# A change to a kernel

A Trainium2 kernel in raw Bass. Each change is traced through the code before it is run; then its result is given, and at the end why.

## The inputs

From the reference program:

~~~python
D_MODEL = 1024
BATCH = 1
SEQ = 1024
DEPTH = 2
CHUNK = 64
N_MIXERS = 2
N_A_LAYERS = (DEPTH + 1) // 2
N_B_LAYERS = DEPTH // 2
RMS_EPS = 1e-6
A_HEAD_DIM = 128
A_HEADS = D_MODEL // A_HEAD_DIM
A_SUB = 16
A_NSUB = CHUNK // A_SUB
B_HEAD_DIM = 64
B_Q_HEADS = D_MODEL // B_HEAD_DIM
B_KV_HEADS = 2
B_GROUP = B_Q_HEADS // B_KV_HEADS
B_KV_WIDTH = B_KV_HEADS * B_HEAD_DIM
WINDOW = 128
WINDOW_CHUNKS = WINDOW // CHUNK
B_IN_WIDTH = D_MODEL + 2 * B_KV_WIDTH + D_MODEL
kernel_name = "hybrid_hgrn2_swa_sink_alibi_sandwich"
_drawn_inputs = setup_inputs
def setup_inputs(seed: int = 0) -> dict:
    key = jax.random.key(seed)
    ks = jax.random.split(key, 12)
    s = D_MODEL ** -0.5
    return {
        "x": jax.random.normal(ks[0], (BATCH, SEQ, D_MODEL), jnp.float32),
        "norm_pre": 1.0 + 0.02 * jax.random.normal(ks[1], (DEPTH, D_MODEL), jnp.float32),
        "norm_post": 1.0 + 0.02 * jax.random.normal(ks[2], (DEPTH, D_MODEL), jnp.float32),
        "a_w_in": s * jax.random.normal(ks[3], (N_A_LAYERS, D_MODEL, 4 * D_MODEL), jnp.float32),
        "a_lb_logits": 0.5 * jax.random.normal(ks[4], (N_A_LAYERS, D_MODEL), jnp.float32),
        "a_norm": 1.0 + 0.02 * jax.random.normal(ks[5], (N_A_LAYERS, D_MODEL), jnp.float32),
        "a_w_out": s * jax.random.normal(ks[6], (N_A_LAYERS, D_MODEL, D_MODEL), jnp.float32),
        "b_w_in": s * jax.random.normal(ks[7], (N_B_LAYERS, D_MODEL, B_IN_WIDTH), jnp.float32),
        "b_sinks": 0.5 * jax.random.normal(ks[8], (N_B_LAYERS, B_Q_HEADS), jnp.float32),
        "b_w_out": s * jax.random.normal(ks[9], (N_B_LAYERS, D_MODEL, D_MODEL), jnp.float32),
    }
def setup_inputs(seed=0):
    import zlib
    import numpy as np
    out = dict(_drawn_inputs(seed))
    spreads = {}
    factors = {'a_norm': 2.851, 'b_sinks': 3.059}
    for name, (base, spread) in spreads.items():
        noise = np.random.default_rng([zlib.crc32(name.encode()), seed]).standard_normal(out[name].shape)
        drawn = base * np.exp(spread * noise) if base else spread * noise
        out[name] = __import__('jax').numpy.asarray(drawn.astype(out[name].dtype))
    for name, factor in factors.items():
        out[name] = (out[name] * factor).astype(out[name].dtype)
    return out
~~~

## The kernel

This version passes the check below. Parts that the changes do not touch are left out, as marked.

~~~python
from collections import namedtuple
import numpy as np
import concourse.bass as bass
from concourse import mybir
F32 = mybir.dt.float32
F32R = mybir.dt.float32r
I32 = mybir.dt.int32
ALU = mybir.AluOpType
ACT = mybir.ActivationFunctionType
AX_X = mybir.AxisListType.X
P = 128
D = 1024
T = 1024
KB = D // P
X_SLOTS = 4
TB = T // P
HALF = 512
EPS = 1e-6
CHUNK = 64
NCH = T // CHUNK
NPAIR = NCH // 2
SUB = 16
HEADS = D // P
A_BLOCKS = 4
A_COLUMN = (D, 0, 3 * D, 2 * D)
DH = 64
KV = 2
NJ = 4
B_KV_BLOCKS = 2
GATE_COLUMN = D + 2 * KV * DH
MASKED = -1.0e30
FIRST_A = 0
FIRST_B = FIRST_A + A_BLOCKS * HEADS
EARLY = (HEADS - 1, 2 * (NJ - 1))
BLK_B = A_BLOCKS * HEADS
BLK_END = BLK_B + B_KV_BLOCKS + 4 * NJ
def build(nc, x, norm_pre, norm_post, a_w_in, a_lb_logits, a_norm, a_w_out, b_w_in, b_sinks,
# ... lines 38 to 40 left out
    def sb(name, shape, dt=F32, offset=None):
        size = int(np.prod(shape[1:])) * 4
        if offset is None:
            offset = at[0]
            at[0] += (size + 31) // 32 * 32
        return nc.alloc_sbuf_tensor_at(name, shape, dt, offset=offset)
    KIB = 1024
# ... lines 48 to 72 left out
    def zoned(zone):
        off = [zone]
        def take(name, shape, dt=F32):
            t = sb(name, shape, dt, offset=off[0])
            off[0] += int(np.prod(shape[1:])) * 4
            return t
        return take
    z = zoned(zone1)
    hA_hi, hA_lo = z("hA_hi", [P, KB, T], F32R), z("hA_lo", [P, KB, T], F32R)
# ... lines 82 to 117 left out
    hB_hi, hB_lo = z("hB_hi", [P, KB, T], F32R), z("hB_lo", [P, KB, T], F32R)
# ... lines 119 to 128 left out
    ps = nc.alloc_psum_tensor("ps", [P, 8, HALF], F32)
    proj_ps = [ps[:, 0:2, :], ps[:, 2:4, :]]
    mix_ps = [ps[:, 4:6, :], ps[:, 6:8, :]]
    def flat(ap):
        return ap.rearrange("p a b -> p (a b)")
# ... lines 134 to 156 left out
    S = namedtuple("Semaphores", names)(*(nc.alloc_semaphore(n) for n in names))
# ... lines 158 to 162 left out
    resid_loaded = (S.resid_loaded0, S.resid_loaded1)
    def low_part(layer, m):
        return (S.out_w_odd_lo if m % 2 else S.out_w_even_lo), 4 * layer + m // 2 + 1
    def out_part(w, m):
        half, k = m // 4, m % 4 * 2
        return w[:, k:k + 2, half * HALF:(half + 1) * HALF]
    def first(value):
        return isinstance(value, int) and value == 0
    def row_tile(dram, t):
        return dram[0, ds(t * P, P), :].rearrange("p (k n) -> p k n", k=KB)
    def mixed_tile(t):
        return mixed[:, :, ds(t * P, P)]
    def gain_row(gains, layer):
        return gains[layer, :].partition_broadcast(P)
    def chunks(buf):
        return buf[:].rearrange("p (n c) -> p n c", c=CHUNK)
    def by_chunk(banks):
        return flat(banks).rearrange("p (n c) -> p n c", c=CHUNK)
    def halves(buf):
        return buf[:].rearrange("p (r e c) -> p r e c", e=2, c=CHUNK)
    def subs(buf):
        return buf[:].rearrange("p (n c) -> p n c", c=SUB)
    mix_flat = [flat(m) for m in mix_ps]
    with nc.Block() as block:
# ... lines 187 to 190 left out
            def load(slot, source, n):
                if not (isinstance(n, int) and n < 2):
                    sp.wait_ge(raw_loaded[slot], 16)
                    sp.wait_ge(S.lo_ready, n - 1)
                sp.dma_start(w_raw[:, slot], source).then_inc(raw_loaded[slot], 16)
            def a_head(h, first_block=0):
                for j in range(first_block, A_BLOCKS):
                    column = h * P + A_COLUMN[j]
                    if not first(h):
                        column = sp.snap(column)
                    load(j % 2, a_cols[:, :, ds(column, P)], h * A_BLOCKS + (FIRST_A + j))
# ... lines 202 to 211 left out
            def load_x(t):
                sp.dma_start(x_in[:, t], x[0, t * P:(t + 1) * P, :]).then_inc(x_in_loaded[t], 16)
# ... lines 214 to 232 left out
        def _(pool):
# ... lines 234 to 250 left out
            def low_weights(layer, raw, w_hi, w_lo):
                for m in range(1, KB, 2):
                    pool.wait_ge(S.out_w_hi, KB * layer + m + 1)
                    pool.tensor_tensor(out_part(w_lo, m), out_part(raw, m), out_part(w_hi, m).bitcast(F32),
                                       ALU.subtract).then_inc(S.out_w_odd_lo, 1)
            low_weights(0, woA_raw, woA_hi, woA_lo)
            pool.wait_ge(S.mixed_ready, HEADS)
            pool.dma_start(gain_post[:], gain_row(norm_post, 0)).then_inc(S.gains_loaded, 16)
            pool.dma_start(gain_pre[:], gain_row(norm_pre, 1)).then_inc(S.gains_loaded, 16)
            def load_resid(source, layer, t, slot):
                pool.wait_ge(S.mix_lo_ready, t + (TB * layer + 1))
                pool.dma_start(mixed_tile(t), row_tile(source, t)).then_inc(resid_loaded[slot], 16)
            def store(target, layer, t, stored):
                pool.wait_ge(S.x1_ready, t + (TB * layer + 1))
                pool.dma_start(row_tile(target, t), mixed_tile(t)).then_inc(stored, 16)
            for slot in range(2):
                load_resid(x, 0, slot, slot)
            with pool.Fori(1, TB // 2) as i:
                for slot in range(2):
                    load_resid(x, 0, i * 2 + slot, slot)
                    store(x1_store, 0, i * 2 + (slot - 2), S.resid_stored)
            for t in range(TB - 2, TB):
                store(x1_store, 0, t, S.resid_stored)
            pool.wait_ge(S.out_tile_done, TB)
            pool.memset(q_even[:], 0.0).then_inc(S.zeroB_set, 1)
            pool.memset(q_odd[:], 0.0).then_inc(S.zeroB_set, 1)
# ... lines 277 to 321 left out
        def _(pe):
            def turn(src, dst):
                for k in range(KB):
                    last = pe.transpose(dst[:, k * P:(k + 1) * P], src[:, k * P:(k + 1) * P], ident[:])
                return last
            def three_pass(dst, w_hi, w_lo, v_hi, v_lo, start, stop):
                pe.matmul(dst, w_hi, v_hi, start=start, stop=False)
                pe.matmul(dst, w_lo, v_hi, start=False, stop=False)
                return pe.matmul(dst, w_hi, v_lo, start=False, stop=stop)
            def project(slot, half, h_hi, h_lo, rows=range(KB)):
                toks = slice(half * HALF, (half + 1) * HALF)
                for k in rows:
                    last = three_pass(proj_ps[slot][:, half, :], split_hi[:, slot, k, :], split_lo[:, slot, k, :],
                                      h_hi[:, k, toks], h_lo[:, k, toks], k == 0, k == KB - 1)
                return last
            pe.wait_ge(S.ident_loaded, 16)
            def turn_in(t):
                pe.wait_ge(S.in_scaled, t + 1)
                turn(x_scaled[:, t % 2], mix_flat[t % 2]).then_inc(S.in_turned, 1)
            for t in range(TB // 2 + 1):
                turn_in(t)
            for j in range(2):
                pe.wait_ge(S.lo_ready, j + 1)
                pe.wait_ge(S.in_lo_ready, TB // 2)
                project(j, 0, hA_hi, hA_lo)
                for t in ((TB // 2 + 1, TB // 2 + 2), (TB - 1,))[j]:
                    turn_in(t)
            pe.wait_ge(S.in_lo_ready, TB)
            for j in range(2):
                project(j, 1, hA_hi, hA_lo).then_inc(S.block_done, 1)
            pe.wait_ge(S.ones_set, 1)
            pe.wait_ge(S.zeros_set, 4)
            def turn_values(p):
                pe.wait_ge(S.val_ready, p + 1)
                turn(val, mix_flat[0]).then_inc(S.val_turned, 1)
            def turn_keys(p):
                pe.wait_ge(S.k_dec_ready, p + 1)
                turn(k_dec, mix_flat[1]).then_inc(S.k_dec_turned, 1)
            def level(k, q, dst, done):
                for r in range(NPAIR):
                    last = pe.matmul(dst[:, r * P:(r + 1) * P], flat(k[:])[:, r * P:(r + 1) * P],
                                     flat(q[:])[:, r * P:(r + 1) * P], start=True, stop=True)
                last.then_inc(done, 1)
            def level3(p):
                pe.wait_ge(S.q3_ready, p + 1)
                pe.wait_ge(S.k3_ready, p + 1)
                pe.wait_ge(S.val_tok_ready, p + 1)
                level(k3, q3, mix_flat[0], S.level3_done)
            def updates(p):
                pe.wait_ge(S.val_tok_ready, p + 1)
                pe.wait_ge(S.k_dec_tok_ready, p + 1)
                for r in range(NPAIR - 1):
                    cols = slice(r * P, (r + 1) * P)
                    last = pe.matmul(mix_flat[1][:, cols], k_dec[:, cols], val[:, cols], start=True, stop=True)
                last.then_inc(S.update_done, 1)
            def level2(p):
                pe.wait_ge(S.k2_ready, p + 1)
                pe.wait_ge(S.level3_kept, p + 1)
                level(k2, q3, mix_flat[0], S.level2_done)
            def level1(p):
                pe.wait_ge(S.k1_ready, p + 1)
                pe.wait_ge(S.q1_ready, p + 1)
                pe.wait_ge(S.state_step, p * (NPAIR - 1) + (NPAIR - 1))
                level(k1, q1, mix_flat[1], S.level1_done)
            def level0(p):
                pe.wait_ge(S.k_dec_a_ready, p + 1)
                pe.wait_ge(S.q_dec_b_ready, p + 1)
                pe.wait_ge(S.level2_kept, p + 1)
                for r in range(NPAIR):
                    last = pe.matmul(mix_ps[0][0:CHUNK, 0, r * CHUNK:(r + 1) * CHUNK], k_dec_a[:, r, :],
                                     q_dec_b[:, r, :], start=True, stop=True)
                last.then_inc(S.level0_done, 1)
            def outputs(p):
                pe.wait_ge(S.level1_kept, p + 1)
                pe.wait_ge(S.level0_kept, p + 1)
                pe.wait_ge(S.q_dec_ready, p + 1)
                for r in range(NPAIR):
                    cols = slice(r * P, (r + 1) * P)
                    last = pe.matmul(mix_flat[1][:, cols], val[:, cols], scores[:, r, :], start=True, stop=r == 0)
                    if r:
                        last = pe.matmul(mix_flat[1][:, cols], state[:, r - 1, :], q_dec[:, cols],
                                         start=False, stop=True)
                last.then_inc(S.o_done, 1)
            def means(p):
                pe.wait_ge(S.o_squared, p + 1)
                for half in range(2):
                    last = pe.matmul(mix_ps[0][:, half, :], ones[:], rstd[:, half * HALF:(half + 1) * HALF],
                                     start=True, stop=True)
                last.then_inc(S.mean_done, 1)
# ... lines 411 to 432 left out
            last_head = HEADS - 1
            def early(t, half, *rows):
                early_rows(0, t, half, range(*rows))
            def out_rows(layer, slot, half, rows):
                w_hi, w_lo = ((woA_hi, woA_lo), (woB_hi, woB_lo))[layer]
                cols = slice(half * HALF, (half + 1) * HALF)
                for k in rows:
                    last = three_pass(proj_ps[slot][:, half, :], split_hi[:, slot, k, :], split_lo[:, slot, k, :],
                                      w_hi[:, k, cols], w_lo[:, k, cols], k == 0, k == KB - 1)
                return last
            def early_rows(layer, t, half, rows):
                if rows[0] == 0 and half == 0:
                    pe.wait_ge(S.early_lo_ready, 2 * layer + t + 1)
                    banks = (((S.gate_ready, HEADS),), ((S.val_ready, HEADS),),
                             ((S.q_even_ready, 2 * NJ - 1), (S.q_odd_ready, 2 * NJ - 1)),
                             ((S.q_even_ready, 2 * NJ), (S.q_odd_ready, 2 * NJ)))[2 * layer + t]
                    for sem, value in banks:
                        pe.wait_ge(sem, value)
                for k in rows:
                    if t == 0 and k % 2 == 0:
                        pe.wait_ge(*low_part(layer, half * 4 + k // 2))
                    out_rows(layer, t, half, range(k, k + 1))
            def out_tile(layer, t, slot):
                pe.wait_ge(S.mix_lo_ready, t + (TB * layer + 1))
                pe.wait_ge(S.y_scaled, t + (TB * layer - 1))
                for half in range(2):
                    last = out_rows(layer, slot, half, range(KB))
                last.then_inc(S.out_tile_done, 1)
            def turn_h(t, slot):
                pe.wait_ge(S.h_scaled, t + 1)
                turn(y_norm[:, slot], mix_flat[slot]).then_inc(S.h_turned, 1)
            turn_values(last_head)
            turn_keys(last_head)
            early(0, 0, 0, 3)
            level3(last_head)
            updates(last_head)
            early(0, 0, 3, EARLY[0])
            level2(last_head)
            early(0, 1, 0, 3)
            level1(last_head)
            early(0, 1, 3, 6)
            level0(last_head)
            early(1, 0, 0, 3)
            outputs(last_head)
            early(0, 1, 6, EARLY[0])
            early(1, 0, 3, 5)
            means(last_head)
            early(1, 0, 5, EARLY[0])
            early(1, 1, 0, 4)
            pe.wait_ge(S.mix_lo_ready, 1)
            for half in range(2):
                last = out_rows(0, 0, half, range(EARLY[0], KB))
            last.then_inc(S.out_tile_done, 1)
            pe.wait_ge(S.mix_lo_ready, 2)
            out_rows(0, 1, 0, range(EARLY[0], KB))
            out_rows(0, 1, 1, range(4, KB)).then_inc(S.out_tile_done, 1)
            with pe.Fori(1, TB // 2) as i:
                for slot in range(2):
                    out_tile(0, i * 2 + slot, slot)
                    turn_h(i * 2 + (slot - 2), slot)
            turn_h(TB - 2, 0)
            pe.wait_ge(S.lo_ready, FIRST_B + 1)
            pe.wait_ge(S.y_scaled, TB - 1)
            pe.wait_ge(S.h_lo_ready, TB // 2)
            project(0, 0, hB_hi, hB_lo)
            pe.wait_ge(S.lo_ready, FIRST_B + 2)
            pe.wait_ge(S.y_scaled, TB)
            project(1, 0, hB_hi, hB_lo)
            turn_h(TB - 1, 1)
            pe.wait_ge(S.h_lo_ready, TB)
            for slot in range(2):
                project(slot, 1, hB_hi, hB_lo).then_inc(S.block_done, 1)
            def logits_of(p, c):
                if c == 0:
                    pe.wait_ge(S.q_even_ready, p * 2 + 2)
                    pe.wait_ge(S.q_odd_ready, p * 2 + 2)
                    pe.wait_ge(S.k_band_ready, p + 1)
                else:
                    pe.wait_ge(S.biased, p * 4 + c)
                for n in range(4):
                    for e, q in enumerate((q_even, q_odd)):
                        col = (2 * n + e) * P
                        last = pe.matmul(mix_flat[0][:, col:col + P], q[:, 4 * c + n].rearrange("p b q -> p (b q)"),
                                         k_band[:, 4 * c + n, :],
                                         start=True, stop=True)
                last.then_inc(S.logits_done, 1)
            def turn_probs(p, c):
                pe.wait_ge(S.probs_ready, p * 4 + (c + 1))
                if c:
                    pe.wait_ge(S.o_ready, p * 4 + c)
                src = logits[:, c % 2].rearrange("p n e k -> p (n e k)")
                turn(src, mix_flat[1]).then_inc(S.probs_turned, 1)
            def values_of(p, c):
                pe.wait_ge(S.probs_t_ready, p * 4 + (c + 1))
                if c == 0:
                    pe.wait_ge(S.v_band_ready, p + 1)
                for n in range(4):
                    for e in range(2):
                        last = pe.matmul(mix_ps[1][e * DH:(e + 1) * DH, 0, n * P:(n + 1) * P],
                                         v_band[:, 4 * c + n, :], probs_t[:, n, e, :], start=True, stop=True)
                last.then_inc(S.pv_done, 1)
            def turn_v(p):
                pe.wait_ge(S.v_raw_ready, 1)
                turn(v_raw, mix_flat[1]).then_inc(S.v_turned, 1)
            def attn(*steps):
                return tuple((lambda p, f=f, c=c: f(p, c)) for f, c in steps)
# ... lines 539 to 542 left out
            def step_projections(i, between):
                for j in range(4):
# ... lines 545 to 553 left out
                    for quarter in range(4):
                        rows = range(quarter % 2 * (KB // 2), (quarter % 2 + 1) * (KB // 2))
                        last = project(j % 2, quarter // 2, hB_hi, hB_lo, rows)
                        if quarter == 3:
                            last.then_inc(S.block_done, 1)
                        elif quarter == 1 and j == 3:
                            last.then_inc(S.last_half, 1)
                        for step in between[4 * j + quarter]:
# ... lines 562 to 567 left out
            logits_of(p, 1)
            early_rows(1, 0, 0, range(EARLY[1]))
            turn_probs(p, 0)
            logits_of(p, 2)
            early_rows(1, 0, 1, range(EARLY[1]))
            values_of(p, 0)
            turn_probs(p, 1)
            logits_of(p, 3)
            early_rows(1, 1, 0, range(EARLY[1]))
            values_of(p, 1)
            turn_probs(p, 2)
            pe.wait_ge(S.mix_lo_ready, TB + 1)
            for half in range(2):
                pe.wait_ge(*low_part(1, half * 4 + 3))
                last = out_rows(1, 0, half, range(EARLY[1], KB))
            last.then_inc(S.out_tile_done, 1)
            values_of(p, 2)
            pe.wait_ge(S.mix_lo_ready, TB + 2)
            out_rows(1, 1, 0, range(EARLY[1], KB))
            turn_probs(p, 3)
            out_rows(1, 1, 1, range(KB)).then_inc(S.out_tile_done, 1)
            values_of(p, 3)
            with pe.Fori(1, TB // 2) as i:
                out_tile(1, i * 2, 0)
                out_tile(1, i * 2 + 1, 1)
        @block.scalar
        def _(act):
            def exp_and_log():
                nc.scalar.preload_act_table_set("natural_log_exp_and_others")
            def inverse_rms(source, junk, col, squared, logged, ready, n, loaded):
# ... lines 598 to 607 left out
            def split_block(n, slot, free):
                act.wait_ge(raw_loaded[slot], (n - slot) * 8 + 16)
                if free is not None:
                    act.wait_ge(*free)
                nc.scalar.copy(split_hi[:, slot], w_raw[:, slot]).then_inc(S.hi_ready, 1)
            def split_out_weights(layer, m, raw, w_hi):
                act.wait_ge(out_w_loaded[m], 16 * layer + 16)
                nc.scalar.copy(out_part(w_hi, m), out_part(raw, m)).then_inc(S.out_w_hi, 1)
            def norm_in(t):
                loaded = [(x_in_loaded[t], 16)]
                if t >= 2:
                    loaded.append((S.in_turned, t - 1))
                inverse_rms(x_in[:, t % X_SLOTS], x_scaled[:, t % 2], t % 2, S.in_squared, S.in_logged,
                            S.in_rms_ready, t + 1, loaded)
            def high_in(t):
                act.wait_ge(S.in_turned, t + 1)
                nc.scalar.copy(hA_hi[:, :, ds(t * P, P)], mix_flat[t % 2].rearrange("p (k n) -> p k n", k=KB))\
                    .then_inc(S.in_hi_ready, 1)
# ... lines 626 to 637 left out
            nc.scalar.activation(log1mlb_col[:], lb_col[:], ACT.Ln, scale=-1.0, bias=one_col[:])\
                .then_inc(S.bound_logged, 1)
            def value_buffer(p):
                act.wait_ge(S.block_done, p * A_BLOCKS + A_BLOCKS)
                nc.scalar.copy(val[:], flat(proj_ps[1])).then_inc(S.val_ready, 1)
            def values_by_token(p):
                act.wait_ge(S.val_turned, p + 1)
                nc.scalar.copy(val[:], mix_flat[0]).then_inc(S.val_tok_ready, 1)
            def keys_by_token(p):
                act.wait_ge(S.k_dec_turned, p + 1)
                nc.scalar.copy(k_dec[:], mix_flat[1]).then_inc(S.k_dec_tok_ready, 1)
# ... lines 649 to 667 left out
            def silu_query(h):
                act.wait_ge(S.block_done, h * A_BLOCKS + 2)
                if not first(h):
                    act.wait_ge(S.q_dec_ready, h)
                nc.scalar.activation(silu_q[:], flat(proj_ps[1]), ACT.Silu).then_inc(S.silu_q_ready, 1)
            def silu_gate(h):
                act.wait_ge(S.block_done, h * A_BLOCKS + 3)
                nc.scalar.activation(mixed[:, ds(h, 1), :].rearrange("p a n -> p (a n)"), flat(proj_ps[0]),
                                     ACT.Silu).then_inc(S.gate_ready, 1)
            def decays_near(h):
                act.wait_ge(S.d3_ready, h + 1)
                act.wait_ge(S.k_gate_ready, h + 1)
                nc.scalar.activation(tmp2[:], tmp1[:], ACT.Exp).then_inc(S.e3q_ready, 1)
                nc.scalar.activation(tmp1[:], tmp1[:], ACT.Exp, scale=-1.0).then_inc(S.e3k_ready, 1)
                act.wait_ge(S.d21_ready, h + 1)
                nc.scalar.activation(tmp3[:], tmp3[:], ACT.Exp).then_inc(S.e21_ready, 1)
# ... lines 684 to 695 left out
            def keep_level0(p):
                act.wait_ge(S.level1_kept, p + 1)
                act.wait_ge(S.level0_done, p + 1)
                nc.scalar.copy(scores[0:CHUNK, :, CHUNK:P],
                               mix_ps[0][0:CHUNK, 0, :].rearrange("p (r c) -> p r c", c=CHUNK))\
                    .then_inc(S.level0_kept, 1)
            def square_output(p):
                act.wait_ge(S.o_done, p + 1)
                nc.scalar.activation(rstd[:], mix_flat[1], ACT.Square).then_inc(S.o_squared, 1)
            def inverse_head_rms(p):
                act.wait_ge(S.mean_done, p + 1)
                nc.scalar.activation(rstd[:], mix_flat[0], ACT.Ln, bias=eps_col[:]).then_inc(S.mean_logged, 1)
                act.wait_ge(S.mean_logged, p + 1)
                nc.scalar.activation(rstd[:], rstd[:], ACT.Exp, scale=-0.5).then_inc(S.rstd_ready, 1)
            def head(h, previous, following):
                def next_block(j):
                    n = h * A_BLOCKS + j
                    split_block(n, j % 2, (S.block_done, n - 1) if not (first(h) and j < 2) else None)
# ... lines 714 to 739 left out
            last = HEADS - 1
            def weights_a(*ms):
                for m in ms:
                    split_out_weights(0, m, woA_raw, woA_hi)
            def split_early(layer, t, free):
                for sem, value in free:
                    act.wait_ge(sem, value)
                rows = slice(0, EARLY[layer])
                nc.scalar.copy(split_hi[:, t, rows], mixed_tile(t)[:, rows]).then_inc(S.early_hi_ready, 1)
            def split_late(layer, t, done):
                act.wait_ge(*done)
                rows = slice(EARLY[layer], KB)
                nc.scalar.copy(split_hi[:, t, rows], mixed_tile(t)[:, rows]).then_inc(S.mix_hi_ready, 1)
            weights_a(0, 1)
            split_early(0, 0, ((S.mixed_ready, HEADS - 1), (S.block_done, BLK_B - 1)))
            value_buffer(last)
            weights_a(2, 3)
            values_by_token(last)
            keys_by_token(last)
            weights_a(4)
            split_early(0, 1, ((S.block_done, BLK_B),))
            weights_a(5, 6)
            keep_level0(last)
            weights_a(7)
            square_output(last)
            inverse_head_rms(last)
            def split_mixed(layer, t, slot, free):
                for sem, value in free:
                    act.wait_ge(sem, value)
                nc.scalar.copy(split_hi[:, slot], mixed_tile(t)).then_inc(S.mix_hi_ready, 1)
            def norm_y(layer, t, slot, buffer):
                loaded = [(S.out_tile_done, t + (TB * layer + 1))]
                if not (isinstance(t, int) and t < 2):
                    loaded.append((S.h_turned, t - 1) if layer == 0 else (S.x1_ready, t + (TB - 1)))
                inverse_rms(flat(proj_ps[slot]), buffer[:, slot], slot, S.y_squared, S.y_logged, S.y_rms,
                            t + (TB * layer + 1), loaded)
            def high_h(t, slot):
                act.wait_ge(S.h_turned, t + 1)
                nc.scalar.copy(hB_hi[:, :, ds(t * P, P)], mix_flat[slot].rearrange("p (k n) -> p k n", k=KB))\
                    .then_inc(S.h_hi_ready, 1)
            def norm_x1(t, slot):
                inverse_rms(mixed_tile(t), y_norm[:, slot].rearrange("p (k n) -> p k n", k=KB), 2 + slot,
                            S.x1_squared, S.x1_logged, S.x1_rms, t + 1, [(S.x1_ready, t + 1)])
            split_late(0, 0, (S.mixed_ready, HEADS))
            split_late(0, 1, (S.mixed_ready, HEADS))
            norm_y(0, 0, 0, y_norm)
            split_mixed(0, 2, 0, ((S.out_tile_done, 1),))
            norm_x1(0, 0)
            norm_y(0, 1, 1, y_norm)
            norm_x1(1, 1)
            with act.Fori(1, TB // 2 - 1) as i:
                for slot in range(2):
                    t = i * 2 + slot
                    split_mixed(0, t + 1, 1 - slot, ((S.out_tile_done, t),))
                    norm_y(0, t, slot, y_norm)
                    high_h(t - 2, slot)
                    norm_x1(t, slot)
            split_mixed(0, TB - 1, 1, ((S.out_tile_done, TB - 2),))
            norm_y(0, TB - 2, 0, y_norm)
            high_h(TB - 4, 0)
            norm_x1(TB - 2, 0)
            split_block(FIRST_B, 0, (S.out_tile_done, TB - 1))
            norm_y(0, TB - 1, 1, y_norm)
            split_block(FIRST_B + 1, 1, (S.out_tile_done, TB))
            high_h(TB - 3, 1)
            norm_x1(TB - 1, 1)
# ... lines 806 to 811 left out
            def next_blk(i, j):
                split_block(i * 4 + (FIRST_B + 2 + j), j % 2, (S.block_done, i * 4 + (BLK_B + j + 1)))
            def gate(i, blk):
                act.wait_ge(S.block_done, i * 4 + (BLK_B + 3 + blk))
                act.wait_ge(S.resid_stored, 16 * TB) if first(i) and blk == 0 else None
                nc.scalar.activation(mixed[:, ds(i * 2 + blk, 1), :].rearrange("p a n -> p (a n)"),
                                     flat(proj_ps[blk]), ACT.Silu).then_inc(S.gate_ready, 1)
            def even_queries(i, blk):
                act.wait_ge(S.zeroB_set, 4)
                act.wait_ge(S.block_done, i * 4 + (BLK_B + 5 + blk))
                if blk == 0 and not first(i):
                    act.wait_ge(S.logits_done, i * 4)
                nc.scalar.activation(q_even[0:DH, :, blk, :], by_chunk(proj_ps[blk])[0:DH], ACT.Copy, scale=DH ** -0.5)\
                    .then_inc(S.q_even_ready, 1)
            def exp_logits(p, c):
                act.wait_ge(S.sink_shifted, p * 4 + (c + 1))
                buf = c % 2
                nc.scalar.activation(sink_exp[:, buf], sink_exp[:, buf], ACT.Exp)
                for n in range(4):
                    for e in range(2):
                        row = n * 2 + e
                        last = nc.scalar.activation(logits[:, buf, n, e, :], logits[:, buf, n, e, :], ACT.Exp,
                                                    bias=neg_max[:, buf, row:row + 1],
                                                    accum_out=row_sum[:, buf, row:row + 1])
                last.then_inc(S.exped, 1)
            def probs_by_key(p, c):
                act.wait_ge(S.probs_turned, p * 4 + (c + 1))
                nc.scalar.copy(probs_t[:].rearrange("p n e k -> p (n e k)"), mix_flat[1])\
                    .then_inc(S.probs_t_ready, 1)
            X, C = exp_logits, probs_by_key
            def step(i, previous, following):
# ... lines 843 to 854 left out
                exp_and_log()
                attend((C, 1), (X, 3), (C, 2))
                if following:
                    next_blk(i, 4)
                even_queries(i, 0)
                attend((C, 3))
            def values_by_token_b():
                act.wait_ge(S.v_turned, 1)
                nc.scalar.copy(v_tok[:].rearrange("p t d -> p (t d)"), mix_flat[1]).then_inc(S.v_tok_ready, 1)
            values_by_token_b()
            step(0, False, True)
            with act.Fori(1, NJ - 1) as i:
                step(i, True, True)
            step(NJ - 1, True, False)
            last = NJ - 1
            def weights_b(*ms):
                for m in ms:
                    split_out_weights(1, m, woB_raw, woB_hi)
            weights_b(0, 1)
            split_early(1, 0, ((S.o_ready, 4 * (NJ - 1)), (S.block_done, BLK_END - 1)))
            even_queries(last, 1)
            weights_b(2, 3)
            exp_logits(last, 0)
            exp_logits(last, 1)
            probs_by_key(last, 0)
            weights_b(4, 5, 6)
            split_early(1, 1, ((S.block_done, BLK_END),))
            exp_logits(last, 2)
            probs_by_key(last, 1)
            split_late(1, 0, (S.o_ready, 4 * NJ - 3))
            split_late(1, 1, (S.o_ready, 4 * NJ - 3))
            weights_b(7)
            exp_logits(last, 3)
            probs_by_key(last, 2)
            norm_y(1, 0, 0, y_last)
            split_mixed(1, 2, 0, ((S.out_tile_done, TB + 1), (S.o_ready, 4 * NJ - 2)))
            probs_by_key(last, 3)
            norm_y(1, 1, 1, y_last)
            split_mixed(1, 3, 1, ((S.out_tile_done, TB + 2),))
            norm_y(1, 2, 0, y_last)
            act.wait_ge(S.o_ready, 4 * NJ)
            with act.Fori(2, TB // 2) as i:
                split_mixed(1, i * 2, 0, ((S.out_tile_done, i * 2 + (TB - 1)),))
                norm_y(1, i * 2 - 1, 1, y_last)
                split_mixed(1, i * 2 + 1, 1, ((S.out_tile_done, i * 2 + TB),))
                norm_y(1, i * 2, 0, y_last)
            norm_y(1, TB - 1, 1, y_last)
        @block.vector
        def _(dve):
            v = nc.vector
            def split_block(n, slot):
                dve.wait_ge(S.hi_ready, n + 1)
                v.tensor_tensor(split_lo[:, slot], w_raw[:, slot], split_hi[:, slot].bitcast(F32), ALU.subtract)\
                    .then_inc(S.lo_ready, 1)
            def split_out_weights(layer, m, raw, w_hi, w_lo):
                dve.wait_ge(S.out_w_hi, KB * layer + m + 1)
                v.tensor_tensor(out_part(w_lo, m), out_part(raw, m), out_part(w_hi, m).bitcast(F32), ALU.subtract)\
                    .then_inc(S.out_w_even_lo, 1)
# ... lines 913 to 918 left out
            def scale_in(t):
                slot = t % 2
                dve.wait_ge(S.in_rms_ready, t + 1)
                v.scalar_tensor_tensor(x_scaled[:, slot], x_in[:, t % X_SLOTS], rms[:, slot:slot + 1], gain_in[:],
                                       ALU.mult, ALU.mult).then_inc(S.in_scaled, 1)
            def low_in(t):
                dve.wait_ge(S.in_hi_ready, t + 1)
                cols = slice(t * P, (t + 1) * P)
                v.tensor_tensor(hA_lo[:, :, cols], mix_flat[t % 2].rearrange("p (k n) -> p k n", k=KB),
                                hA_hi[:, :, cols].bitcast(F32), ALU.subtract).then_inc(S.in_lo_ready, 1)
            for t in range(TB):
                scale_in(t)
# ... lines 931 to 947 left out
            def keep(n, bank, done, kept, p):
                dve.wait_ge(S.zeros_set, 4)
                if n == 2:
                    dve.wait_ge(S.level2_kept, p + 1)
                dve.wait_ge(done, p + 1)
                mask = masks[:, n:n + 1, :].broadcast_to([P, NPAIR, P])
                v.copy_predicated(scores[:], mask, mix_flat[bank].rearrange("p (r c) -> p r c", c=P))\
                    .then_inc(kept, 1)
            def states(p):
                dve.wait_ge(S.update_done, p + 1)
                for r in range(NPAIR - 1):
                    update = mix_flat[1][:, r * P:(r + 1) * P]
                    if r == 0:
                        v.tensor_copy(state[:, 0, :], update).then_inc(S.state_step, 1)
                    else:
                        dve.wait_ge(S.state_step, p * (NPAIR - 1) + r)
                        v.scalar_tensor_tensor(state[:, r, :], state[:, r - 1, :], pair_decay[:, r:r + 1], update,
                                               ALU.mult, ALU.add).then_inc(S.state_step, 1)
# ... lines 966 to 975 left out
            def cumulate(h):
                dve.wait_ge(S.f_neg_log, h + 1)
                v.tensor_tensor(b_cum[:], b_cum[:], tmp3[:], ALU.add).then_inc(S.log_f_full, 1)
                dve.wait_ge(S.log_f_full, h + 1)
                v.tensor_tensor_scan(b_cum[:], scan_keep[:], b_cum[:], 0.0, ALU.mult, ALU.add)\
                    .then_inc(S.b_ready, 1)
            b_subs, b_chunks, b_halves = subs(b_cum), chunks(b_cum), halves(b_cum)
            b_quads = b_cum[:].rearrange("p (n s c) -> p n s c", s=2, c=SUB)
            HC = CHUNK // 2
# ... lines 985 to 1080 left out
            def split_early(layer, t):
                dve.wait_ge(S.early_hi_ready, 2 * layer + t + 1)
                rows = slice(0, EARLY[layer])
                v.tensor_tensor(split_lo[:, t, rows], mixed_tile(t)[:, rows], split_hi[:, t, rows].bitcast(F32),
                                ALU.subtract).then_inc(S.early_lo_ready, 1)
            def split_late(layer, t):
                dve.wait_ge(S.mix_hi_ready, TB * layer + t + 1)
                rows = slice(EARLY[layer], KB)
                v.tensor_tensor(split_lo[:, t, rows], mixed_tile(t)[:, rows], split_hi[:, t, rows].bitcast(F32),
                                ALU.subtract).then_inc(S.mix_lo_ready, 1)
            def weights_a(m):
                split_out_weights(0, m, woA_raw, woA_hi, woA_lo)
            weights_a(0)
            split_early(0, 0)
            weights_a(2)
            keep(0, 0, S.level3_done, S.level3_kept, last)
            states(last)
            keep(1, 0, S.level2_done, S.level2_kept, last)
            weights_a(4)
            weights_a(6)
            keep(2, 1, S.level1_done, S.level1_kept, last)
            split_early(0, 1)
            norm_and_gate(last)
            def split_mixed(layer, t, slot):
                dve.wait_ge(S.mix_hi_ready, t + (TB * layer + 1))
                v.tensor_tensor(split_lo[:, slot], mixed_tile(t), split_hi[:, slot].bitcast(F32), ALU.subtract)\
                    .then_inc(S.mix_lo_ready, 1)
            def add_y(layer, t, slot, buffer, gain):
                n = t + (TB * layer + 1)
                dve.wait_ge(S.y_rms, n)
                v.scalar_tensor_tensor(buffer[:, slot], flat(proj_ps[slot]), rms[:, slot:slot + 1], gain[:],
                                       ALU.mult, ALU.mult).then_inc(S.y_scaled, 1)
                dve.wait_ge(S.y_scaled, n)
                dve.wait_ge(resid_loaded[slot], (t - slot) * 8 + (64 * layer + 16))
                v.tensor_tensor(mixed_tile(t), buffer[:, slot].rearrange("p (k n) -> p k n", k=KB), mixed_tile(t),
                                ALU.add).then_inc(S.x1_ready, 1)
            def low_h(t, slot):
                dve.wait_ge(S.h_hi_ready, t + 1)
                cols = ds(t * P, P)
                v.tensor_tensor(hB_lo[:, :, cols], mix_flat[slot].rearrange("p (k n) -> p k n", k=KB),
                                hB_hi[:, :, cols].bitcast(F32), ALU.subtract).then_inc(S.h_lo_ready, 1)
            def scale_h(t, slot):
                dve.wait_ge(S.x1_rms, t + 1)
                v.scalar_tensor_tensor(y_norm[:, slot].rearrange("p (k n) -> p k n", k=KB), mixed_tile(t),
                                       rms[:, 2 + slot:3 + slot], gain_pre[:].rearrange("p (k n) -> p k n", k=KB),
                                       ALU.mult, ALU.mult).then_inc(S.h_scaled, 1)
            split_late(0, 0)
            split_late(0, 1)
            dve.wait_ge(S.gains_loaded, 32)
            add_y(0, 0, 0, y_norm, gain_post)
            split_mixed(0, 2, 0)
            scale_h(0, 0)
            add_y(0, 1, 1, y_norm, gain_post)
            scale_h(1, 1)
            with dve.Fori(1, TB // 2 - 1) as i:
                for slot in range(2):
                    t = i * 2 + slot
                    split_mixed(0, t + 1, 1 - slot)
                    add_y(0, t, slot, y_norm, gain_post)
                    low_h(t - 2, slot)
                    scale_h(t, slot)
            split_mixed(0, TB - 1, 1)
            add_y(0, TB - 2, 0, y_norm, gain_post)
            low_h(TB - 4, 0)
# ... lines 1145 to 1155 left out
            dve.wait_ge(S.sinks_negated, 1)
            def odd_queries(i, blk):
                dve.wait_ge(S.zeroB_set, 4)
                dve.wait_ge(S.block_done, i * 4 + (BLK_B + 5 + blk))
                if blk == 0 and not first(i):
                    dve.wait_ge(S.logits_done, i * 4)
                v.tensor_scalar(q_odd[DH:P, :, blk, :], by_chunk(proj_ps[blk])[DH:P], DH ** -0.5, None, ALU.mult)\
                    .then_inc(S.q_odd_ready, 1)
            def shift(p, c):
                n, buf = p * 4 + (c + 1), c % 2
                dve.wait_ge(S.logits_done, n)
                lg = logits[:, buf].rearrange("p (r n) e k -> p r (n e k)", r=2)
                table = bias[:, ds(p, 1), :].broadcast_to([P, 2, 4 * P])
                v.tensor_tensor(lg, mix_flat[0].rearrange("p (r m) -> p r m", r=2), table, ALU.add)\
                    .then_inc(S.biased, 1)
                dve.wait_ge(S.biased, n)
                if c == 0:
                    v.memset(logits[:, buf, 0, :, CHUNK:P], MASKED).then_inc(S.edge_masked, 1)
                    dve.wait_ge(S.edge_masked, p + 1)
                by_row = logits[:, buf].rearrange("p n e k -> p (n e) k")
                v.tensor_reduce(neg_max[:, buf], by_row, AX_X, ALU.max).then_inc(S.max_part, 1)
                dve.wait_ge(S.max_part, n)
                rows = neg_max[:, buf].rearrange("p (n e) -> p n e", e=2)
                neg_sinks = sink[:, ds(p, 1), :].broadcast_to([P, 4, 2])
                v.scalar_tensor_tensor(rows, rows, -1.0, neg_sinks, ALU.mult, ALU.min).then_inc(S.max_ready, 1)
                dve.wait_ge(S.max_ready, n)
                v.tensor_tensor(sink_exp[:, buf].rearrange("p (n e) -> p n e", e=2), rows, neg_sinks, ALU.subtract)\
                    .then_inc(S.sink_shifted, 1)
            def normalise(p, c):
                n, buf = p * 4 + (c + 1), c % 2
                by_row = logits[:, buf].rearrange("p n e k -> p (n e) k")
                dve.wait_ge(S.exped, n)
                v.tensor_tensor(row_sum[:, buf], row_sum[:, buf], sink_exp[:, buf], ALU.add).then_inc(S.sum_ready, 1)
                dve.wait_ge(S.sum_ready, n)
                v.reciprocal(row_sum[:, buf], row_sum[:, buf]).then_inc(S.inverse_ready, 1)
                dve.wait_ge(S.inverse_ready, n)
                v.tensor_tensor(by_row, by_row, row_sum[:, buf].unsqueeze(2).broadcast_to([P, 8, P]), ALU.mult)\
                    .then_inc(S.probs_ready, 1)
            def gate_output(p, c):
                dve.wait_ge(S.pv_done, p * 4 + (c + 1))
                dve.wait_ge(S.gate_ready, p * 2 + (HEADS + 2))
                for blk in range(2):
                    dst = mixed[:, ds(p * 2 + blk, 1), 4 * CHUNK * c:4 * CHUNK * (c + 1)]\
                        .rearrange("p a (n q) -> p (a n) q", q=CHUNK)
                    src = mix_ps[1][:, 0, :].rearrange("p (n b q) -> p n b q", b=2, q=CHUNK)[:, :, blk, :]
                    last = v.tensor_tensor(dst, src, dst, ALU.mult)
                last.then_inc(S.o_ready, 1)
            M, N, G = shift, normalise, gate_output
            def step(i, previous, following):
                attend = (lambda *steps: [f(i - 1, c) for f, c in steps]) if previous else (lambda *steps: None)
                n = i * 4 + (FIRST_B + 2)
                if previous:
                    split_block(n + 1, 1)
                    odd_queries(i - 1, 1)
                attend((M, 0), (M, 1))
                split_block(n + 2, 0)
                attend((N, 0), (M, 2), (N, 1), (G, 0))
                split_block(n + 3, 1)
                attend((M, 3), (G, 1), (N, 2), (N, 3), (G, 2))
                if following:
                    split_block(n + 4, 0)
                odd_queries(i, 0)
                attend((G, 3))
            step(0, False, True)
            with dve.Fori(1, NJ - 1) as i:
                step(i, True, True)
            step(NJ - 1, True, False)
            last = NJ - 1
            def weights_b(m):
                split_out_weights(1, m, woB_raw, woB_hi, woB_lo)
            weights_b(0)
            split_early(1, 0)
            odd_queries(last, 1)
            weights_b(2)
            shift(last, 0)
            shift(last, 1)
            normalise(last, 0)
            weights_b(4)
            weights_b(6)
            split_early(1, 1)
            shift(last, 2)
            normalise(last, 1)
            gate_output(last, 0)
            split_late(1, 0)
            split_late(1, 1)
            gate_output(last, 1)
            shift(last, 3)
            normalise(last, 2)
            normalise(last, 3)
            gate_output(last, 2)
            dve.wait_ge(S.gain_last_loaded, 16)
            add_y(1, 0, 0, y_last, gain_last)
            split_mixed(1, 2, 0)
            gate_output(last, 3)
            add_y(1, 1, 1, y_last, gain_last)
            split_mixed(1, 3, 1)
            add_y(1, 2, 0, y_last, gain_last)
            with dve.Fori(2, TB // 2) as i:
                split_mixed(1, i * 2, 0)
                add_y(1, i * 2 - 1, 1, y_last, gain_last)
                split_mixed(1, i * 2 + 1, 1)
                add_y(1, i * 2, 0, y_last, gain_last)
            add_y(1, TB - 1, 1, y_last, gain_last)
# ... lines 1259 to 1281 left out
def kernel(**inputs):
# ... lines 1283 to 1289 left out
    handles = [nc.dram_tensor(f"in_{n}", a.shape, mybir.dt.from_np(a.dtype), kind="ExternalInput").ap()
               for n, a in arrays.items()]
    out = nc.dram_tensor("out", (1, T, D), F32, kind="ExternalOutput").ap()
    x1_store = nc.dram_tensor("x1_store", (1, T, D), F32).ap()
# ... lines 1294 to 1297 left out
~~~

## The check

Each version is built for the chip and then run in the instruction-level simulator with its race detector on. The run must end, and the outputs must be finite and agree with the reference within bounds. A version can fail by a data race, a semaphore race, a deadlock, NaN or inf, wrong values, a read of memory that it has not written, or a refusal by the build. The simulator fills memory that was never written with NaN and refuses most reads of bytes that still belong to an earlier tile. The race detector takes semaphore waits and drains, with what follows from them, as order. Queue order serves between TensorE's matmuls and transposes, except in the row-tile case below; on another engine it does not order a compute instruction's write after an earlier compute instruction's read, whatever the distance. It also counts as data races, when nothing orders them, two engines on one PSUM bank and 32-partition quadrant, reads included; two matmuls from different row tiles of one tiling mode into one bank and quadrant; and two Pool instructions in which different Q7 cores both read or both write the same 16 partitions, the cores being counted from each operand's start partition. A wait on an engine's compute instruction covers its earlier compute instructions. Most reads of SBUF or PSUM bytes last written under another tensor's name are refused, padding included.

## Change 1, to the kernel above

~~~diff
--- before.py
+++ after.py
@@ -343,9 +343,11 @@
             for j in range(2):
                 pe.wait_ge(S.lo_ready, j + 1)
                 pe.wait_ge(S.in_lo_ready, TB // 2)
-                project(j, 0, hA_hi, hA_lo)
-                for t in ((TB // 2 + 1, TB // 2 + 2), (TB - 1,))[j]:
-                    turn_in(t)
+                project(j, 0, hA_hi, hA_lo, range(KB // 2))
+                turn_in(TB // 2 + 1 + 2 * j)
+                project(j, 0, hA_hi, hA_lo, range(KB // 2, KB))
+                if j == 0:
+                    turn_in(TB // 2 + 2)
             pe.wait_ge(S.in_lo_ready, TB)
             for j in range(2):
                 project(j, 1, hA_hi, hA_lo).then_inc(S.block_done, 1)
@@ -463,29 +465,28 @@
                 turn(y_norm[:, slot], mix_flat[slot]).then_inc(S.h_turned, 1)
             turn_values(last_head)
             turn_keys(last_head)
-            early(0, 0, 0, 3)
+            early(0, 0, 0, 2)
             level3(last_head)
             updates(last_head)
-            early(0, 0, 3, EARLY[0])
+            early(0, 0, 2, EARLY[0])
             level2(last_head)
-            early(0, 1, 0, 3)
             level1(last_head)
-            early(0, 1, 3, 6)
+            early(0, 1, 0, 4)
             level0(last_head)
-            early(1, 0, 0, 3)
+            early(0, 1, 4, 6)
             outputs(last_head)
             early(0, 1, 6, EARLY[0])
-            early(1, 0, 3, 5)
+            early(1, 0, 0, 1)
             means(last_head)
-            early(1, 0, 5, EARLY[0])
-            early(1, 1, 0, 4)
+            early(1, 0, 1, EARLY[0])
+            early(1, 1, 0, 2)
             pe.wait_ge(S.mix_lo_ready, 1)
             for half in range(2):
                 last = out_rows(0, 0, half, range(EARLY[0], KB))
             last.then_inc(S.out_tile_done, 1)
             pe.wait_ge(S.mix_lo_ready, 2)
             out_rows(0, 1, 0, range(EARLY[0], KB))
-            out_rows(0, 1, 1, range(4, KB)).then_inc(S.out_tile_done, 1)
+            out_rows(0, 1, 1, range(2, KB)).then_inc(S.out_tile_done, 1)
             with pe.Fori(1, TB // 2) as i:
                 for slot in range(2):
                     out_tile(0, i * 2 + slot, slot)
@@ -497,8 +498,9 @@
             project(0, 0, hB_hi, hB_lo)
             pe.wait_ge(S.lo_ready, FIRST_B + 2)
             pe.wait_ge(S.y_scaled, TB)
-            project(1, 0, hB_hi, hB_lo)
+            project(1, 0, hB_hi, hB_lo, range(KB // 2))
             turn_h(TB - 1, 1)
+            project(1, 0, hB_hi, hB_lo, range(KB // 2, KB))
             pe.wait_ge(S.h_lo_ready, TB)
             for slot in range(2):
                 project(slot, 1, hB_hi, hB_lo).then_inc(S.block_done, 1)
@@ -575,17 +577,18 @@
             logits_of(p, 3)
             early_rows(1, 1, 0, range(EARLY[1]))
             values_of(p, 1)
-            turn_probs(p, 2)
             pe.wait_ge(S.mix_lo_ready, TB + 1)
             for half in range(2):
                 pe.wait_ge(*low_part(1, half * 4 + 3))
                 last = out_rows(1, 0, half, range(EARLY[1], KB))
             last.then_inc(S.out_tile_done, 1)
-            values_of(p, 2)
+            turn_probs(p, 2)
             pe.wait_ge(S.mix_lo_ready, TB + 2)
             out_rows(1, 1, 0, range(EARLY[1], KB))
+            values_of(p, 2)
+            out_rows(1, 1, 1, range(KB // 2))
             turn_probs(p, 3)
-            out_rows(1, 1, 1, range(KB)).then_inc(S.out_tile_done, 1)
+            out_rows(1, 1, 1, range(KB // 2, KB)).then_inc(S.out_tile_done, 1)
             values_of(p, 3)
             with pe.Fori(1, TB // 2) as i:
                 out_tile(1, i * 2, 0)
@@ -750,13 +753,13 @@
                 act.wait_ge(*done)
                 rows = slice(EARLY[layer], KB)
                 nc.scalar.copy(split_hi[:, t, rows], mixed_tile(t)[:, rows]).then_inc(S.mix_hi_ready, 1)
-            weights_a(0, 1)
+            weights_a(0)
+            value_buffer(last)
+            weights_a(1)
             split_early(0, 0, ((S.mixed_ready, HEADS - 1), (S.block_done, BLK_B - 1)))
-            value_buffer(last)
-            weights_a(2, 3)
             values_by_token(last)
             keys_by_token(last)
-            weights_a(4)
+            weights_a(2, 3, 4)
             split_early(0, 1, ((S.block_done, BLK_B),))
             weights_a(5, 6)
             keep_level0(last)
@@ -782,8 +785,8 @@
                             S.x1_squared, S.x1_logged, S.x1_rms, t + 1, [(S.x1_ready, t + 1)])
             split_late(0, 0, (S.mixed_ready, HEADS))
             split_late(0, 1, (S.mixed_ready, HEADS))
+            split_mixed(0, 2, 0, ((S.out_tile_done, 1),))
             norm_y(0, 0, 0, y_norm)
-            split_mixed(0, 2, 0, ((S.out_tile_done, 1),))
             norm_x1(0, 0)
             norm_y(0, 1, 1, y_norm)
             norm_x1(1, 1)
@@ -871,18 +874,19 @@
                 for m in ms:
                     split_out_weights(1, m, woB_raw, woB_hi)
             weights_b(0, 1)
+            even_queries(last, 1)
             split_early(1, 0, ((S.o_ready, 4 * (NJ - 1)), (S.block_done, BLK_END - 1)))
-            even_queries(last, 1)
-            weights_b(2, 3)
+            weights_b(2, 3, 4)
             exp_logits(last, 0)
+            weights_b(5)
             exp_logits(last, 1)
             probs_by_key(last, 0)
-            weights_b(4, 5, 6)
+            weights_b(6)
             split_early(1, 1, ((S.block_done, BLK_END),))
             exp_logits(last, 2)
-            probs_by_key(last, 1)
             split_late(1, 0, (S.o_ready, 4 * NJ - 3))
             split_late(1, 1, (S.o_ready, 4 * NJ - 3))
+            probs_by_key(last, 1)
             weights_b(7)
             exp_logits(last, 3)
             probs_by_key(last, 2)
@@ -1095,8 +1099,8 @@
             weights_a(2)
             keep(0, 0, S.level3_done, S.level3_kept, last)
             states(last)
+            weights_a(4)
             keep(1, 0, S.level2_done, S.level2_kept, last)
-            weights_a(4)
             weights_a(6)
             keep(2, 1, S.level1_done, S.level1_kept, last)
             split_early(0, 1)
@@ -1127,8 +1131,8 @@
             split_late(0, 0)
             split_late(0, 1)
             dve.wait_ge(S.gains_loaded, 32)
+            split_mixed(0, 2, 0)
             add_y(0, 0, 0, y_norm, gain_post)
-            split_mixed(0, 2, 0)
             scale_h(0, 0)
             add_y(0, 1, 1, y_norm, gain_post)
             scale_h(1, 1)
@@ -1207,9 +1211,9 @@
                 if previous:
                     split_block(n + 1, 1)
                     odd_queries(i - 1, 1)
-                attend((M, 0), (M, 1))
+                attend((M, 0), (M, 1), (N, 0))
                 split_block(n + 2, 0)
-                attend((N, 0), (M, 2), (N, 1), (G, 0))
+                attend((M, 2), (N, 1), (G, 0))
                 split_block(n + 3, 1)
                 attend((M, 3), (G, 1), (N, 2), (N, 3), (G, 2))
                 if following:
@@ -1223,24 +1227,24 @@
             last = NJ - 1
             def weights_b(m):
                 split_out_weights(1, m, woB_raw, woB_hi, woB_lo)
+            odd_queries(last, 1)
             weights_b(0)
             split_early(1, 0)
-            odd_queries(last, 1)
             weights_b(2)
             shift(last, 0)
+            weights_b(4)
             shift(last, 1)
             normalise(last, 0)
-            weights_b(4)
             weights_b(6)
             split_early(1, 1)
+            normalise(last, 1)
             shift(last, 2)
-            normalise(last, 1)
             gate_output(last, 0)
             split_late(1, 0)
             split_late(1, 1)
+            normalise(last, 2)
+            shift(last, 3)
             gate_output(last, 1)
-            shift(last, 3)
-            normalise(last, 2)
             normalise(last, 3)
             gate_output(last, 2)
             dve.wait_ge(S.gain_last_loaded, 16)
~~~

### Trace

1. The hunks in order:
- PE input stage: both `project(j, 0, ...)` calls split at `KB // 2`; `turn_in(5)`, `(6)`, `(7)` re-placed; banks 0-3 and 4-7.
- PE layer-0 tail: `early` ranges moved; `out_rows(0, 1, 1, range(2, KB))`.
- PE B entry: `turn_h(TB - 1, 1)` inside `project(1, 0)`.
- PE layer-1 tail: `turn_probs(p, 2)` and `values_of(p, 2)` later; half 1 of tile 1 split around `turn_probs(p, 3)`.
- Scalar: `value_buffer(last)`, `weights_a`, `split_mixed(0, 2, 0)`, `even_queries(last, 1)`, `weights_b` and `probs_by_key(last, 1)` moved.
- Vector: `weights_a(4)`, `split_mixed(0, 2, 0)`, `(N, 0)` in `step`, `odd_queries(last, 1)`, `weights_b(4)`, `normalise` and `shift` moved.

2. Input stage. For j=0 the order is rows 0-3, turn 5, rows 4-7, turn 6; for j=1, rows 0-3, turn 7, rows 4-7. The expression `TB // 2 + 1 + 2 * j` gives 5 and 7. The turns remain 5, 6, 7, each after the same `lo_ready` and `in_lo_ready` waits. Could a transpose clear an open accumulation? The Trainium skill's PSUM page limits a start's clear to its own bank and quadrants. Turns write banks 4-7 and the open groups are in banks 0 and 2. `k == 0` and `k == KB - 1` still mark start and stop once. Turns 5, 6 and 7 overwrite tiles 3, 4 and 5. Tile 3 is covered by `in_lo_ready` 4. Tiles 4 and 5 rest on the wait `in_scaled, t + 1`; part of that vector order is left out, but the order of turns and their waits is unaltered, and no wait was removed.

3. Layer-0 row coverage. Tile 0 half 0: 0-1, 2-6, then 7. Half 1: 0-3, 4-5, 6, 7. Tile 1 half 0: 0, 1-6, 7. Half 1: 0-1, 2-7. No gap or repeat. Does `if t == 0 and k % 2 == 0` still wait for every low part? Pieces start at 0, 2 and 0, 4, 6, so m=0..3 and m=4..7 are all waited for before row 7 or tile 1 reads them. `early(1, 0, 0, 1)` begins at row 0 of half 0, so `early_lo_ready` 2 and `val_ready` 8 are taken before bank 2.

4. Does the new scalar order close a cycle in layer 0? Scalar: w0, `value_buffer` (block_done 32), w1, early tile 0, values, keys, w2-4, early tile 1, w5-6, `keep_level0`, w7. Vector: w0, early tile 0, w2, keep 0, states, w4, keep 1, w6, keep 2, early tile 1. PE: turn values, turn keys, rows 0-1 (needing even low 1), level3, updates, rows 2-6.
Vector w2 needs `out_w_hi` 3, after `keys_by_token`, which needs only `turn_keys`, ahead of every early row. Rows 2-6 need m=1, 2, 3, none of which waits for level2. Vector w4 needs `out_w_hi` 5, supplied without keep 1. Rows 4-5 of half 1 need m=6, which needs keep 1 and so level2_done, already issued. Row 6 needs w7, after `keep_level0`, after level0, issued earlier. `early(1, 0, 0, 1)` needs keep 2, after level1. No cycle.

5. `value_buffer(last)` now precedes the wait on `mixed_ready` 7. Who reads `val` then? Printed readers are PE's `turn`, `updates` and `outputs`. Head 6's uses must precede the write, and `block_done` 32 is a PE increment. Where those uses sit relative to block 32 is in `head_projections`, left out; the function's own wait is the same one used in the loop. `turn_values` then writes banks 4-5, whose printed last reader, `inverse_head_rms`, is on the scalar engine ahead of this copy. The body of `norm_and_gate` is left out; no printed line makes `val` its scratch. `values_by_token` and `keys_by_token` still follow the `mixed_ready` wait.

6. `split_mixed(0, 2, 0)` moved ahead of `norm_y` and `add_y`. Scalar writes `split_hi[:, 0]` after `out_tile_done` 1, when PE has finished tile 0; vector follows `mix_hi_ready` 3. PE can reach tile 2 sooner. Can it overwrite proj_ps[0] before `add_y(0)` reads it? `out_tile` waits `y_scaled` >= 2 - 1 = 1, which is exactly that read. Pool's reload of mixed tile 2 waits `mix_lo_ready` 3, which follows both splits. Closed.

7. B entry. `turn_h(7)` writes banks 6-7 while bank 2 is open. `h_scaled` 8 does not depend on rows 4-7 of that project, and it was already needed before `h_lo_ready` 8. Closed.

8. Loop, `(N, 0)` before `split_block(n + 2, 0)`. N0 waits for X0 on scalar. Part of scalar `step` is left out, so could X0 sit behind something needing block j=2? Blocks have n + j. Gates wait for blocks 0 and 1 (`BLK_B + 3 + blk`); `next_blk(i, 2)` and `(i, 3)` also wait for blocks 0 and 1. The items waiting on block 2, `next_blk(i, 4)` and `even_queries(i, 0)`, are printed after `(X, 3)`. Nothing ahead of X0 therefore needs block 2 directly. An indirect need through PE's `between` would have to pass a probability step, which already needed X0. For i=0 `attend` does nothing; i=1 and i=3 have the same relation.

9. Layer-1 tail, weights. `BLK_END` = 32+2+16 = 50, and `even_queries(last, 1)` waits 12+32+6 = 50. It and `odd_queries` now precede the splits of m=2 to 7. m=4 and m=5 move ahead of exp 0 and exp 1. If woB shares space with hB's second token half, that was read until block 50, and both engines have passed that wait. The loads' own guards (`out_weights`) are left out; `out_w_loaded[m]` is still waited for.

10. Layer-1 tail as a cycle search, p=3. Vector: shift 0, w4, shift 1, norm 0, w6, early 1, norm 1, shift 2, gate 0, late, late, norm 2, shift 3, gate 1, norm 3, gate 2. Scalar: w2-4, X0, w5, X1, C0, w6, early 1, X2, late, late, C1, w7, X3, C2.
- Vector w4 needs `out_w_hi` 13, issued before X0.
- PE half-1 rows need m=6: scalar w6 after C0, after `turn_probs(0)`, already issued.
- Norm 1 needs X1; `turn_probs(1)` needs norm 1 and gate 0; gate 0 needs values 0. All are earlier.
- Scalar late splits wait `o_ready` 13 = gate 0, then C1 follows; `values_of(1)` needs C1.
- Norm 2 needs X2, ahead of the late splits. Shift 3 needs `logits_of(3)`, which needs shift 2 only. Gate 1 needs values 1.
- `turn_probs(2)` needs norm 2 and gate 1. C2 follows X3 (shift 3), then values 2, gate 2, `turn_probs(3)`, C3, values 3.
No cycle.

11. Buffers in that tail. Shift 2 writes `logits[:, 0]`, read by `turn_probs(0)`; its wait on `logits_done` 15 covers that turn. Shift 3 waits 16, after `turn_probs(1)`. `row_sum[:, 1]` is rewritten by X3, which waits for shift 3, after norm 1. `turn_probs(2)` overwrites bank 6 only after `o_ready` 14, and `turn_probs(3)` only after 15. The split of tile 1 half 1 is 0-3 then 4-7 in bank 3, and the transposes between them go to banks 6-7. Its weight lows, m=4 to 7, were waited for by tile 0. Closed.

12. Forecast. No wait, count or operand shape is broken by the printed lines. The riskiest new accesses are the earlier `weights_b(4)` write, closed by `block_done` 50, and N0 before the block-2 split, closed by the printed place of `next_blk(i, 4)`. A pass is expected; the remaining doubt lies in left-out load guards and head code.

Verdict before the run: it passes the check (chance of passing: 88 in 100).

### Result

The version failed with a semaphore race.

~~~text
SemaphoreRace: DVE (I-3703) waits for semaphore $119 resid_loaded0 >= 16, which can be met by Pool (I-287) (incremented it to 16) and also by Pool (I-310) (incremented it to 32): on hardware the wait may pass after either.
~~~

## Trying a fix

The message: DVE's wait for `resid_loaded0` at 16 is the one in `add_y(0, 0, 0, ...)`; Pool I-287 is the tile 0 load that brings it to 16, and I-310 the tile 2 load that brings it to 32. Tile 2's load waits only for `mix_lo_ready` 3, given by DVE's `split_mixed(0, 2, 0)`. Before the change that split followed `add_y`, so its signal implied that the wait had passed. The Vector hunk moved it ahead, and I-310 is now ordered after neither the wait nor tile 0's completion: parts of both loads can make up 16. Step 6 checked only the data. One repair is to order the second load after the first one's completion. A Pool wait does that without holding up the moved split. Slot 1 is safe: `split_mixed(0, 3, 1)` still follows `add_y(0, 1, ...)`; the printed later splits keep this order.

~~~diff
--- before.py
+++ after.py
@@ -266,4 +266,5 @@
             for slot in range(2):
                 load_resid(x, 0, slot, slot)
+            pool.wait_ge(resid_loaded[0], 16)
             with pool.Fori(1, TB // 2) as i:
                 for slot in range(2):
~~~

Pool now issues tile 2's load only after `resid_loaded0` has reached 16, so the increments to 32 follow those that DVE's wait counts, and both waits for 16 are safe. Tile 0's load needs only `mix_lo_ready` 1, already passed by Pool, so no cycle arises, and no count changes. The remaining risk is a fault that the first one hid, most likely in left-out load guards or head code. Chance of passing: 84 in 100.

The patched version passed the check.

The run confirms that the ordered second increment was all the check still lacked; the patched version was not run on a chip. The patch cures the fault. It gives up only the overlap of tile 0's load with tile 2's, and every hunk of the change stays. `dve.wait_ge(resid_loaded[0], 16)` ahead of the moved `split_mixed(0, 2, 0)` would also give the order, but would hold that split until the load has landed.

## Why change 1 failed

The rule that decides: where a wait counts a DMA's increments, an increment that it did not count is safe only when it is ordered after that wait or after the increments that the wait counted. Before the change, DVE's own sequence gave the first of these; the patch gives the second.

The Trainium skill's DMA page gives the mechanism: the 16 engines finish independently, so two DMAs in flight on one semaphore can fill the count before the first has landed. A chip could be harmed: `add_y` could add a partly loaded residual tile. No chip run shows it.

The trace in hindsight. Step 6 went wrong: "Pool's reload of mixed tile 2 waits `mix_lo_ready` 3, which follows both splits. Closed." It checked the bytes of tile 2 and the PSUM overwrite, and did not ask what an earlier reload does to the reload's own semaphore.

The printed `add_y` waits for `(t - slot) * 8 + (64 * layer + 16)`, and the printed `.then_inc(resid_loaded[slot], 16)` serves tiles 0 and 2 alike. Setting these beside the swapped DVE calls shows the race.

Step 12's "No wait, count or operand shape is broken by the printed lines" fails for the same reason: the wait for tile 0's load no longer tells that load from the next. The layer-1 tail keeps `add_y(1, 0, 0, ...)` before `split_mixed(1, 2, 0)`, so the same swap is not made there; the loads of that layer are among the lines left out.

To carry over. When a change moves an instruction whose increment releases a DMA, check every wait on that DMA's own semaphore: the next DMA's increments must still be ordered after the wait for the previous count, or after the increments that this wait counts, for instance by a wait for the previous DMA ahead of the release or on the issuer.
